# A change to a kernel

A Trainium2 kernel in raw Bass. Each change is traced through the code before it is run; then its result is given, and at the end why.

## The inputs

From the reference program:

~~~python
D_MODEL = 1024
BATCH = 1
SEQ = 512
DEPTH = 2
N_MIXERS = 2
S5_GROUP = 16
S5_GROUPS = D_MODEL // S5_GROUP
S5_STATE = 64
N_HEADS = 16
HEAD_DIM = D_MODEL // N_HEADS
IDX_HEADS = 8
IDX_DIM = 64
TOPK_MAX = 256
Q_BLOCK = 128
ROPE_THETA = 10000.0
D_FF = ((8 * D_MODEL // 3 + 255) // 256) * 256
N_S5 = (DEPTH + 1) // 2
N_DSA = DEPTH // 2
DSA_PROJ = 3 * D_MODEL + IDX_HEADS * IDX_DIM + IDX_DIM + IDX_HEADS
EPS = 1e-6
DEPTH_2 = 1
HEAD_DIM_2 = 64
MEM_LEN = 256
NORM_EPS = 1e-6
NEG = -1e30
SCALE = HEAD_DIM_2 ** -0.5
A_HEADS = 4
A_CONFIGS = ((128, 1), (512, 4), (2048, 16))
B_HEADS = 4
SB_BLOCK = 128
C_HEADS = 4
C_KV_HEADS = 2
C_WINDOW = 128
D_HEADS = 4
MOBA_BLOCK = 256
MOBA_TOPK = 3
MOBA_QCHUNK = 16
BAND_BLOCK = 128
REL_BUCKETS = 32
REL_MAX_DIST = 2048
A_BIAS_LO = 0
C_BIAS_LO = A_HEADS
D_BIAS_LO = A_HEADS + C_HEADS
REL_HEADS = A_HEADS + C_HEADS + D_HEADS
X_HEADS = 4
X_HEAD_DIM = 64
X_W = X_HEADS * X_HEAD_DIM
X_SCALE = X_HEAD_DIM ** -0.5
def setup_inputs(seed=0):
    out = dict(first_inputs(seed))
    for name, value in second_inputs(seed + 1).items():
        if name != "x":
            out[name + "_2"] = value
    return out
def setup_inputs(seed=0):
    import zlib
    import numpy as np
    out = dict(_drawn_inputs(seed))
    spreads = {}
    factors = {'s5_lambda_re': 8.0,
     'dsa_q_norm': 8.0,
     'dsa_k_norm': 8.0,
     'g_mix_2': 3.471,
     'g_group_2': 4.552,
     'sinks_2': 8.0,
     'g_cross_2': 8.0,
     'g_mem_2': 8.0,
     'g_mlp_2': 4.118,
     'g_final_2': 2.745}
    for name, (base, spread) in spreads.items():
        noise = np.random.default_rng([zlib.crc32(name.encode()), seed]).standard_normal(out[name].shape)
        drawn = base * np.exp(spread * noise) if base else spread * noise
        out[name] = jnp.asarray(drawn.astype(out[name].dtype))
    for name, factor in factors.items():
        out[name] = (out[name] * factor).astype(out[name].dtype)
    return out
~~~

## The kernel

This version passes the check below. Parts that the changes do not touch are left out, as marked.

~~~python
from contextlib import ExitStack
import numpy as np
import concourse.bass as bass
from concourse import mybir
F32 = mybir.dt.float32
F32R = mybir.dt.float32r
I32 = mybir.dt.int32
ALU = mybir.AluOpType
ACT = mybir.ActivationFunctionType
AX = mybir.AxisListType
P = 128
S = 512
D = 1024
TB = S // P
KT = D // P
EPS = 1e-6
NEG = -1e30
G, GH, GP = 64, 16, 64
CH = P // GH
NC = S // CH
# ... lines 21 to 23 left out
HD = 64
# ... lines 25 to 28 left out
DSA_W = 3 * D + NI * HD + HD + NI
# ... lines 30 to 38 left out
SLOT = 2048
GAINS = ["norm_mix0", "norm_mix1", "norm_ffn0", "norm_ffn1", "g_mix", "g_cross", "g_mem", "g_mlp", "g_group"]
def shape_constants():
    f = np.float32
    row, col = np.arange(P)[:, None], np.arange(P)[None, :]
    masks = np.stack([np.where(col <= row, 0, NEG), col >= row, col < row], 1).astype(f)
    inv = f(10000.0) ** (-np.arange(0, HD, 2, dtype=f) / f(HD))
    ang = np.arange(S, dtype=f)[:, None] * inv[None, :]
    cos, sin = np.cos(ang).astype(f), np.sin(ang).astype(f)
    rope = np.stack([np.concatenate([cos, cos], 1), np.concatenate([-sin, sin], 1)])
    rope = np.ascontiguousarray(rope.reshape(2, TB, P, HD).transpose(2, 0, 1, 3))
    dist = np.arange(BIAS_W) - (P - 1)
    n = np.maximum(dist, 0)
    big = 16 + (np.log(np.maximum(n, 1).astype(f) / f(16)) / f(np.log(128.0)) * f(16)).astype(np.int32)
    bucket = np.where(n < 16, n, np.minimum(big, BUCKETS - 1))
    times = np.where(dist >= 0, (n <= 128).astype(int) + (n % 4 == 0) + (n % 16 == 0), 0)
    basis = np.zeros((BUCKETS + 3, BIAS_W), f)
    basis[bucket, np.arange(BIAS_W)] = 1
    basis[BUCKETS] = np.where(times > 0, np.log(np.maximum(times, 1)), NEG)
    basis[BUCKETS + 1] = np.where((dist >= 0) & (dist < 128), 0, NEG)
    basis[BUCKETS + 2] = np.where(dist >= 0, 0, NEG)
    pick = np.zeros((3, NREL), f)
    pick[np.arange(NREL) // 4, np.arange(NREL)] = 1
    sign = np.where(np.arange(P) < GP, 1, -1).astype(f)[:, None]
    return {
        "c_ident": np.eye(P, dtype=f), "c_masks": masks, "c_rope": rope, "c_basis": basis, "c_pick": pick,
        "c_sign": sign,
    }
GLU_SLOT, GLU_SLOTS = 0, 8
FFN_SLOT = [8, 61]
FFN_DOWN = [4, 4, 4, 4, 4, 2]
DSA_SLOT = 42
WO_SLOT = 57
HIN_SLOT = 95
MEM_SLOT = 107
HOUT_SLOT = 109
XQ_SLOT = 113
XO_SLOT = 114
MLP_SLOT = [115, 131]
SLOTS = 147
FFN_TILE, HIN_TILE, MEM_TILE, XQ_TILE, MLP_TILE = [0, 22], 44, 52, 53, [54, 62]
GLU_PANEL, FFN_PANEL, DSA_PANEL, WO_PANEL, HIN_PANEL = 0, [4, 16], 6, 14, 18
MEM_PANEL, HOUT_PANEL, XO_PANEL, MLP_PANEL = 20, 21, 23, [25, 27]
FFN_HID, MLP_HID = [0, 22], [44, 52]
def program(nc, w, out):
    with ExitStack() as ctx:
        def sem(name):
            return ctx.enter_context(nc.semaphore(name))
        def fixed(name, shape, dt=F32):
            return ctx.enter_context(nc.sbuf_tensor(name, shape, dt))
        x_res = fixed("x_res", [P, TB, D])
        xT_hi = fixed("xT_hi", [P, KT, S], F32R)
        xT_lo = fixed("xT_lo", [P, KT, S], F32R)
        raw = fixed("raw", [P, 2, SLOT])
        w_hi = fixed("w_hi", [P, 2, SLOT], F32R)
        w_lo = fixed("w_lo", [P, 2, SLOT], F32R)
        arena = fixed("arena", [P, 2 * FT * S])
        spare = fixed("spare", [P, 3072])
        ident = fixed("ident", [P, P])
        masks = fixed("masks", [P, 3, P])
        sign = fixed("sign", [P, 1])
        gain_rows = fixed("gain_rows", [len(GAINS) * KT, P])
# ... lines 101 to 106 stand in the diff
        rstd = fixed("rstd", [P, 64])
        r8 = fixed("r8", [P, G])
        neg_max = fixed("neg_max", [P, 4])
        row_sum = fixed("row_sum", [P, 4])
        inv_sum = fixed("inv_sum", [P, 4])
        sinks = fixed("sinks", [P, 4])
        sinks_neg = fixed("sinks_neg", [P, 4])
        rope = fixed("rope", [P, 2, TB, HD])
        rope_q = fixed("rope_q", [P, 2, TB, HD])
        rope_k = fixed("rope_k", [P, 2, TB, HD])
        gain_qk = fixed("gain_qk", [P, 2, HD])
        head_ss = fixed("head_ss", [P, 3, 8])
        head_rs = fixed("head_rs", [P, 3, 8])
        w_idx = fixed("w_idx", [P, TB, NI])
        top = fixed("top", [P, 8])
        above = fixed("above", [P, 1])
        sink_e = fixed("sink_e", [P, 4])
        PS = ctx.enter_context(nc.psum_tensor("PS", [P, 8, 512], F32))
        KB = 1024
        region_at = {n: nc.lookup_mloc(t).addr for n, t in (
            ("arena", arena), ("spare", spare), ("x_hi", xT_hi), ("x_lo", xT_lo), ("w_hi", w_hi), ("w_lo", w_lo), ("raw", raw),
            ("x_res", x_res), ("rope_q", rope_q), ("rope_k", rope_k))}
        def place(name, where, at, shape, dt=F32):
            return nc.alloc_sbuf_tensor_at(name, shape, dt, offset=region_at[where] + at)
        u = place("u", "arena", 0, [NC, G, CH, GH])
        y = place("y", "arena", 0, [NC, NB, CH, P])
        xp = place("xp", "arena", 32 * KB, [NC, CH, D])
        tab_c = place("tab_c", "arena", 32 * KB, [P, G, NC])
        tab_s = place("tab_s", "arena", 48 * KB, [P, G, NC])
        b_n = place("b_n", "arena", 64 * KB, [P, G, GH])
        b_s = place("b_s", "arena", 68 * KB, [P, G, GH])
        c_n = place("c_n", "arena", 72 * KB, [P, G, GH])
        c_s = place("c_s", "arena", 76 * KB, [P, G, GH])
        decay = place("decay", "arena", 80 * KB, [P, GB, NC])
        tmp_b = place("tmp_b", "arena", 82 * KB, [P, GB, CH, GH])
        pw_r = place("pw_r", "spare", 0, [P, G, CH + 1])
        pw_i = place("pw_i", "spare", 2304, [P, G, CH + 1])
        pw_rs = place("pw_rs", "spare", 4608, [P, G, CH + 1])
        pw_is = place("pw_is", "spare", 6912, [P, G, CH + 1])
        uT = place("uT", "x_hi", 0, [P, G, NC])
        nat_b = place("nat_b", "x_lo", 0, [G, 3, GP, GH])
        nat_c = place("nat_c", "x_hi", 0, [P, NB, 3, GP])
        nat_l = place("nat_l", "x_lo", 12 * KB, [G, 2, 2, GP])
        out_a = [place("out_a0", "x_lo", 0, [P, GB, CH + 1, GH]), place("out_a1", "x_res", 8704, [P, GB, CH + 1, GH]),
                 place("out_a2", "raw", 8 * KB, [P, GB, CH + 1, GH])]
        out_b = place("out_b", "w_lo", 12 * KB, [P, GB, CH, GH])
        in_w = place("in_w", "x_lo", 4608, [P, GB, CH, GH])
        small = place("small", "w_hi", 0, [P, 32, G])
        in_t = place("in_t", "w_hi", 0, [P, GB, 2, GP])
        in_s = place("in_s", "w_hi", 4 * KB, [P, GB, 2, GP])
        taps = place("taps", "w_hi", 8 * KB, [P, GB, CH, GH])
        lag = place("lag", "w_hi", 12 * KB, [GH, GB, CH, GH])
        bar = place("bar", "w_lo", 0, [P, 2, G, GH])
        prod1 = place("prod1", "w_lo", 0, [P, G, NC // 4])
        prod2 = place("prod2", "w_lo", 4 * KB, [P, G, NC // 4])
        part1 = place("part1", "w_lo", 0, [P, GB, NC // 2])
        part2 = place("part2", "w_lo", 4 * KB, [P, GB, NC // 2])
        spin_p = place("spin_p", "spare", 9216, [P, 6, G])
        half_p = [place("half_p0", "x_lo", 8704, [P, (G - GB * POOL_TABLES) * NC // 4]), place("half_p1", "x_lo", 12 * KB, [P, (G - GB * POOL_TABLES) * NC // 4])]
        spin = place("spin", "rope_q", 0, [P, 6, G])
        v1 = place("v1", "w_lo", 0, [P, GB, NC])
        v2 = place("v2", "w_lo", 2 * KB, [P, GB, NC])
# ... lines 169 to 193 left out
        ki_raw = place("ki_raw", "spare", 0, [P, TB, HD + NI])
        relu_i = place("relu_i", "spare", 2 * KB, [P, 2, 512])
        ki_n = place("ki_n", "spare", 8 * KB, [P, TB, HD])
        ki_c = place("ki_c", "spare", 1152, [P, TB, HD])
        ki_st = place("ki_st", "spare", 9 * KB, [P, TB, 3, HD])
# ... lines 199 to 234 left out
        ld_x, ld_lam, ld_par, ld_rows, ld_const, ld_late, ld_res, stored = (
            sem("ld_x"), sem("ld_lam"), sem("ld_par"), sem("ld_rows"), sem("ld_const"), sem("ld_late"), sem("ld_res"), sem("stored"))
# ... lines 237 to 241 left out
        s5_par, s5_outa, s5_outb, s5_inw, s5_dec, s5_skip = sem("s5_par"), sem("s5_outa"), sem("s5_outb"), sem("s5_inw"), sem("s5_dec"), sem("s5_skip")
        s5_step, s5_spin, s5_tab, s5_half = sem("s5_step"), sem("s5_spin"), sem("s5_tab"), sem("s5_half")
        s5_lag, s5_lag_sb, s5_taps, s5_zero = sem("s5_lag"), sem("s5_lag_sb"), sem("s5_taps"), sem("s5_zero")
        s5_int, s5_int_sb, s5_v, s5_rot, s5_cz, s5_y, s5_gelu = (
            sem("s5_int"), sem("s5_int_sb"), sem("s5_v"), sem("s5_rot"), sem("s5_cz"), sem("s5_y"), sem("s5_gelu"))
        x_final = sem("x_final")
        ld_qk, qk_tables = sem("ld_qk"), sem("qk_tables")
        head_sq_done, head_sum, head_rstd, head_norm, head_sin, head_cos, head_done = (
            sem("head_sq_done"), sem("head_sum"), sem("head_rstd"), sem("head_norm"), sem("head_sin"), sem("head_cos"), sem("head_done"))
        head_t, head_t_sb = sem("head_t"), sem("head_t_sb")
        ki_squared = sem("ki_squared")
        ki_sq, ki_rs, ki_done, ki_t, ki_t_sb = sem("ki_sq"), sem("ki_rs"), sem("ki_done"), sem("ki_t"), sem("ki_t_sb")
        idx_dot, idx_relu, idx_sum, idx_chosen = sem("idx_dot"), sem("idx_relu"), sem("idx_sum"), sem("idx_chosen")
        q_padded, at_dot, at_logit, at_max, at_prob, at_turn, at_turn_sb, at_pv, at_inv, at_out = (
            sem("q_padded"), sem("at_dot"), sem("at_logit"), sem("at_max"), sem("at_prob"), sem("at_turn"),
            sem("at_turn_sb"), sem("at_pv"), sem("at_inv"), sem("at_out"))
        ld_bias, bias_row, bias_row_sb, bias_out, ld_bias_t = (
            sem("ld_bias"), sem("bias_row"), sem("bias_row_sb"), sem("bias_out"), sem("ld_bias_t"))
        grp_sq, grp_rstd, grp_norm = sem("grp_sq"), sem("grp_rstd"), sem("grp_norm")
        ld_mem, mem_sq, mem_rstd, mem_norm, ld_last = sem("ld_mem"), sem("mem_sq"), sem("mem_rstd"), sem("mem_norm"), sem("ld_last")
        gains_t, gains_sb = sem("gains_t"), sem("gains_sb")
        block = ctx.enter_context(nc.Block())
        def f32(ap):
            return ap.bitcast(F32)
        dsa_units = []
        for b in range(TB):
            for h in range(NH):
                mask = masks[:, 0, :] if b == 0 else chosen[:, BLK[b]:BLK[b] + P * (b + 1)]
                dsa_units.append((qT[:, h // 2, P * b:P * b + P], kT[:, h // 2, 0:P * (b + 1)], mask,
                                  [v_dsa[:, k, P * (h // 2):P * (h // 2) + P] for k in range(b + 1)], h % 2,
                                  o_nat[:, b, HD * h:HD * h + HD], None))
        def hybrid_units(group):
            q_at, k_at, rel, v, v_at = {"a": (0, 2, 0, v_ab, 0), "b": (4, 6, None, v_ab, 256),
                                        "c": (8, 10, 4, v_cd, 0), "d": (12, 14, 8, v_cd, 128)}[group]
            units = []
            for b in range(TB):
                for h in range(4):
                    first = max(0, b - 1) if group == "c" else 0
                    k_tile = (0, 1, 1, 0)[h] if group == "c" else h // 2
                    v_head = h // 2 if group == "c" else h
                    v_cols = slice(v_at + P * (v_head // 2), v_at + P * (v_head // 2) + P)
                    o_at = 256 * "abcd".index(group) + HD * h
                    units.append((hqk[:, q_at + h // 2, P * b:P * b + P],
                                  hqk[:, k_at + k_tile, P * first:P * (b + 1)],
                                  None if rel is None else bias[:, rel + h, 0:P * (b + 1 - first)][:, ::-1],
                                  [v[:, k, v_cols] for k in range(first, b + 1)], v_head % 2,
                                  o_nat[:, b, o_at:o_at + HD], h if group == "c" else None))
            return units
        soft_units = hybrid_units("a") + hybrid_units("c") + hybrid_units("d")
        stick_units = hybrid_units("b")
        mem_units = [(qxT[:, h // 2, P * b:P * b + P], kxT[:, h // 2, :], None,
                      [vx[:, m, P * (h // 2):P * (h // 2) + P] for m in range(2)], h % 2,
                      ox[:, b, HD * h:HD * h + HD], None)
                     for b in range(TB) for h in range(4)]
        DSA_UNIT, SOFT_UNIT, STICK_UNIT, MEM_UNIT = 0, 64, 112, 128
        def head_copied(e):
            return TB * (DSA_PANEL + 1 + (e >= TB)) + e + 1
        @block.sync
        def _(sp):
            for j, name in ((0, "s5_lambda_re"), (1, "s5_lambda_im")):
                for half in range(2):
                    sp.dma_start(nat_l[:, j, half, :], w[name][0]).then_inc(ld_lam, 16)
# ... lines 304 to 309 stand in the diff
            sp.dma_start(skip[:, :, :].rearrange("p g h -> p (g h)"), w["s5_d"][0:1, :].broadcast_to([GH, D])).then_inc(ld_rows, 16)
            def slot_free(g):
                sp.wait_ge(w_split, g - 1)
            def put(par, dst, src):
                sp.dma_start(dst, src).then_inc(w_raw[par], 16)
            def load_pair(par, a, b, n):
                v = raw[:, par, 0:KT * 2 * n].rearrange("p (k t n) -> p k t n", t=2, n=n)
                put(par, v[:, :, 0, :], a)
                put(par, v[:, :, 1, :], b)
            def load_rows(par, src, n):
                m = src.shape[1]
                v = raw[:, par, 0:m * n].rearrange("p (k n) -> p k n", n=n)
                put(par, v[:, 0:m // 2, :], src[:, 0:m // 2, :])
                put(par, v[:, m // 2:m, :], src[:, m // 2:m, :])
            def tiles(ap):
                return ap.rearrange("(k p) n -> p k n", p=P)
            glu = tiles(w["s5_w_glu"][0])
            for j in range(4):
                for k in range(0, KT, 4):
                    g = GLU_SLOT + 2 * j + k // 4
                    if g >= 2:
                        slot_free(g)
                    v = raw[:, g % 2, :].rearrange("p (k t n) -> p k t n", t=2, n=256)
                    put(g % 2, v[:, :, 0, :], glu[:, k:k + 4, 256 * j:256 * j + 256])
                    put(g % 2, v[:, :, 1, :], glu[:, k:k + 4, D + 256 * j:D + 256 * j + 256])
                    if g == 0:
                        sp.wait_ge(s5_zero, 1)
                        for b in range(NB):
                            sp.wait_ge(s5_lag_sb, b + 1)
                            if b >= 1:
                                sp.wait_ge(s5_y, b)
                            for s in range(CH):
                                sp.dma_start(taps[GH * s:GH * s + GH, :, s:CH, :].rearrange("p g t h -> p g (t h)"),
                                             lag[:, :, 0:CH - s, :].rearrange("p g t h -> p g (t h)")).then_inc(s5_taps, 16)
                if j == 0:
                    sp.wait_ge(s5_gelu, NB)
                    sp.dma_start(x_res[:, :, :], w["x"].rearrange("(b p) d -> p b d", p=P)).then_inc(ld_res, 16)
            def ffn_loads(layer):
                up = tiles(w["ffn_w_gate_up"][layer])
                down = tiles(w["ffn_w_down"][layer])
                g0 = FFN_SLOT[layer]
                with sp.Fori(0, FT // 2) as i:
                    for j in range(2):
                        slot_free(i * 2 + (g0 + j))
                        v = raw[:, (g0 + j) % 2, :].rearrange("p (k t n) -> p k t n", t=2, n=P)
                        put((g0 + j) % 2, v[:, :, 0, :], up[:, :, bass.ds(i * (2 * P) + j * P, P)])
                        put((g0 + j) % 2, v[:, :, 1, :], up[:, :, bass.ds(i * (2 * P) + (FF + j * P), P)])
                g0 += FT
                with sp.Fori(0, 2) as i:
                    k = 0
                    for j, m in enumerate(FFN_DOWN):
                        slot_free(i * len(FFN_DOWN) + (g0 + j))
                        load_rows((g0 + j) % 2, down[:, k:k + m, bass.ds(i * 512, 512)], 512)
                        k += m
            ffn_loads(0)
            def panel_loads(g0, src, n, kt=KT):
                for k in range(0, kt, 4):
                    slot_free(g0 + k // 4)
                    load_rows((g0 + k // 4) % 2, src[:, k:k + 4, :], n)
            w_in = tiles(w["dsa_w_in"][0])
            panel_loads(DSA_SLOT, w_in[:, :, 3 * D:3 * D + 512], 512)
# ... lines 371 to 377 left out
            sp.wait_ge(hid_done, FFN_HID[1] + FT + 2)
            sp.dma_start(basis[:, :], w["c_basis"]).then_inc(ld_bias, 16)
            sp.dma_start(table[0:BUCKETS, :], w["rel_table_2"]).then_inc(ld_bias, 16)
            sp.dma_start(table[BUCKETS:BUCKETS + 3, :], w["c_pick"]).then_inc(ld_bias, 16)
# ... lines 382 to 387 left out
            for j, c in enumerate((768, 1024, 1536)):
# ... lines 389 to 394 left out
            for j, c in enumerate((2048, 2304)):
# ... lines 396 to 413 left out
            sp.wait_ge(w_used, HIN_SLOT + 12)
            sp.dma_start(mem[:, :, :], w["mem_2"].rearrange("(b p) d -> p b d", p=P)).then_inc(ld_mem, 16)
# ... lines 416 to 421 left out
            sp.dma_start(g_last[:, :], w["g_final_2"].rearrange("(a d) -> a d", a=1).broadcast_to([P, D])).then_inc(ld_last, 16)
            up, down = tiles(w["w_up_2"][0]), tiles(w["w_down_2"][0])
            for part in range(MLP_PARTS):
                g0 = MLP_SLOT[part]
                with sp.Fori(0, MT // 4) as i:
# ... lines 427 to 432 left out
                with sp.Fori(0, 2) as i:
# ... lines 434 to 437 left out
            for tb in range(TB):
                sp.wait_ge(x_final, tb + 1)
                sp.dma_start(out[P * tb:P * tb + P, :], x_out[:, tb, :]).then_inc(stored, 16)
            sp.wait_ge(stored, 16 * TB)
        @block.gpsimd
        def _(pool):
# ... lines 444 to 452 left out
            pool.wait_ge(ld_const, 16 * 2)
            for half in range(2):
                link(pool.tensor_scalar(half_mask[:, half:half + 1], sign[:, :], 1.0 - 2 * half, 0.0, ALU.mult, ALU.max))
# ... lines 456 to 461 left out
            pool.tensor_tensor(skip[:, :, :], skip[:, :, :], ident[0:GH, 0:GH].unsqueeze(1).broadcast_to([GH, G, GH]), ALU.mult).then_inc(s5_skip, 1)
# ... lines 463 to 466 left out
            q_re, q_im = (small[:, i, :].unsqueeze(2).broadcast_to([P, G, GH]) for i in (15, 16))
# ... lines 468 to 474 left out
            def output_rest(b):
                gs = slice(GB * b, GB * b + GB)
                cn = c_n[:, gs, :].unsqueeze(2).broadcast_to([P, GB, CH, GH])
                cs = c_s[:, gs, :].unsqueeze(2).broadcast_to([P, GB, CH, GH])
                pr = pw_r[:, gs, 1:CH + 1].unsqueeze(3).broadcast_to([P, GB, CH, GH])
                pi = pw_is[:, gs, 1:CH + 1].unsqueeze(3).broadcast_to([P, GB, CH, GH])
# ... lines 481 to 486 left out
            def rotated(o_r, o_i, x_r, x_i, y_r, y_i, groups, n):
                y_r, y_i = (y.unsqueeze(2).broadcast_to([P, groups, n]) for y in (y_r, y_i))
# ... lines 489 to 559 left out
            def head_rsqrt(n):
# ... lines 561 to 563 left out
                rsqrt(head_rs[:, n % 2, :], head_ss[:, n % 2, :], 8, 1.0 / HD).then_inc(head_rstd, 1)
            def head_cosine(e, table, tb):
# ... lines 566 to 571 left out
                pool.tensor_tensor(head_c[:, e % 2, :].rearrange("p (h d) -> p h d", d=HD),
                                   head_n[:, e % 3, :].rearrange("p (h d) -> p h d", d=HD),
                                   table[:, 0, tb, :].unsqueeze(1).broadcast_to([P, 8, HD]), ALU.mult).then_inc(head_cos, 1)
            pool.wait_ge(qk_tables, 1)
            split_run(DSA_SLOT + 2, 1)
            for tb in range(TB):
                if tb == TB - 1:
                    split_run(DSA_SLOT + 3, 1)
                head_cosine(tb, rope, tb)
            split_run(DSA_SLOT + 4, 1)
            pool.wait_ge(ki_sq, 1)
            rsqrt(head_rs[:, 2, 0:TB], head_ss[:, 2, 0:TB], TB, 1.0 / HD).then_inc(ki_rs, 1)
# ... lines 584 to 594 left out
            split_run(DSA_SLOT + 13, 2)
            def invert_sum(units, u0, e):
                c, sink = slice(e % 4, e % 4 + 1), units[e][6]
                pool.wait_ge(at_prob, u0 + e + 1)
                if e >= 4:
                    pool.wait_ge(at_out, u0 + e - 3)
                if sink is not None:
                    link(pool.tensor_tensor(row_sum[:, c], row_sum[:, c], sink_e[:, c], ALU.add))
                pool.tensor_tensor(inv_sum[:, c], row_sum[:, c], minus_one[:, 0:1], ALU.pow).then_inc(at_inv, 1)
            def pad_queries(units, u0, first=0, last=None, soft=True):
                n = len(units)
                for t in range(first, n if last is None else last):
                    if soft and t >= 4:
                        invert_sum(units, u0, t - 4)
                    if u0 + t >= 4:
                        pool.wait_ge(at_dot, u0 + t - 3)
                    pool.tensor_tensor(q_pad[:, (u0 + t) % 4, :], units[t][0], half_mask[:, t % 2:t % 2 + 1].broadcast_to([P, P]),
                                       ALU.mult).then_inc(q_padded, 1)
                if soft and last is None:
                    for e in range(n - 4, n):
                        invert_sum(units, u0, e)
            pool.wait_ge(head_done, 5 * TB)
            pool.wait_ge(head_t_sb, 20)
            pad_queries(dsa_units, DSA_UNIT, 0, 4)
            split_run(WO_SLOT, 1)
            pad_queries(dsa_units, DSA_UNIT, 4, 44)
            split_run(WO_SLOT + 1, 1)
            pad_queries(dsa_units, DSA_UNIT, 44)
            split_run(WO_SLOT + 2, 3)
            norm_rstd(2)
            split_run(WO_SLOT + 5, 1)
            ffn_split(1)
            split_run(HIN_SLOT + 2, 10)
            pool.wait_ge(t_free, HIN_TILE + 10)
            pad_queries(soft_units, SOFT_UNIT, 0, 4)
            split_run(MEM_SLOT, 1)
            pad_queries(soft_units, SOFT_UNIT, 4, 14)
            split_run(MEM_SLOT + 1, 1)
            pad_queries(soft_units, SOFT_UNIT, 14)
            pad_queries(stick_units, STICK_UNIT, 0, 10, soft=False)
            pool.wait_ge(mem_sq, 2)
            rsqrt(rstd[:, 32:34], ssq[:, 32:34], 2, 1.0 / D).then_inc(mem_rstd, 1)
            pad_queries(stick_units, STICK_UNIT, 10, soft=False)
            pool.wait_ge(grp_sq, 4 * TB)
            rsqrt(rstd[:, 16:32], ssq[:, 16:32], 16, 1.0 / 256).then_inc(grp_rstd, 1)
            split_run(MEM_SLOT + 2, 2)
            split_run(HOUT_SLOT + 2, 3)
            norm_rstd(4)
            split_run(HOUT_SLOT + 5, 1)
            pool.wait_ge(t_free, XQ_TILE + 3)
            pad_queries(mem_units, MEM_UNIT)
            split_run(XQ_SLOT + 2, 1)
            norm_rstd(5)
            split_run(XO_SLOT + 2, 1)
            for part in range(MLP_PARTS):
                g0 = MLP_SLOT[part] + 2
                with pool.Fori(0, MT // 4) as i:
                    for j in range(2):
                        split_rest(i * 2 + (g0 + j), (g0 + j) % 2)
                split_run(g0 + MT // 2, MT // 2)
            norm_rstd(6)
        @block.scalar
# ... lines 657 to 673 stand in the diff
                steps[0] += 1
                act.wait_ge(a_step, steps[0])
            def square(first, last):
                act.wait_ge(ld_x, 16)
                for s in range(first, last):
                    if s >= 1:
                        act.wait_ge(s5_sq, s)
# ... lines 681 to 686 stand in the diff
            act.wait_ge(s5_nat, 3)
            act.activation(b_s[:, :, :].rearrange("p g h -> p h g"),
                           PS[:, 3:5, :].rearrange("p b (h g) -> p (b h) g", g=G), ACT.Copy).then_inc(s5_nat_sb, 1)
            square(0, 3)
            act.wait_ge(s5_ang, 1)
            act.activation(small[:, 12, :], small[:, 11, :], ACT.Sin).then_inc(s5_sin, 1)
            act.activation(small[:, 13, :], small[:, 11, :], ACT.Sin, scale=0.5).then_inc(s5_sin, 1)
            square(3, CH)
            act.wait_ge(s5_nat, 4)
            act.activation(c_n[:, :, :].rearrange("p g h -> p (g h)"), PS[:, 5:7, :].rearrange("p b n -> p (b n)"), ACT.Copy).then_inc(s5_nat_sb, 1)
            act.wait_ge(s5_nat, 5)
            act.activation(c_s[:, 0:G // 2, :].rearrange("p g h -> p (g h)"), PS[:, 7, :], ACT.Copy).then_inc(s5_nat_sb, 1)
            act.wait_ge(s5_nat, 6)
            act.activation(c_s[:, G // 2:G, :].rearrange("p g h -> p (g h)"), PS[:, 1, :], ACT.Copy).then_inc(s5_nat_sb, 1)
            act.wait_ge(gains_t, 1)
            act.activation(gains[:, :], PS[:, 0, 0:len(GAINS) * KT], ACT.Copy).then_inc(gains_sb, 1)
            act.wait_ge(s5_rstd, 1)
            for s in range(CH):
                act.activation(u[:, :, s, :], xp[:, s, :].rearrange("p (g h) -> p g h", h=GH), ACT.Copy,
                               scale=rstd[0:NC, s:s + 1]).then_inc(s5_u, 1)
            def gelu(b):
                act.wait_ge(s5_y, b + 1)
                act.activation(y[:, b, :, :].rearrange("p t (g h) -> p g t h", h=GH),
                               PS[0:NC, 6:8, :].rearrange("p b (g t h) -> p (b g) t h", t=CH, h=GH), ACT.Gelu_apprx_tanh).then_inc(s5_gelu, 1)
            def decay_out(b):
                if b >= 1:
                    act.wait_ge(s5_cz, b)
                act.activation(decay[:, :, 1:NC], r8[:, GB * b:GB * b + GB].unsqueeze(2).broadcast_to([P, GB, NC - 1]), ACT.Copy).then_inc(s5_dec, 1)
            def maps_out(b):
                act.wait_ge(s5_int, b + 1)
                if b >= 1:
                    act.wait_ge(s5_v, b)
                pt = PS[:, 2:4, :].rearrange("p b (g r q) -> p (b g) r q", r=2, q=GP)
                act.activation(in_t[:, :, :, :], pt, ACT.Copy)
                act.activation(in_s[:, :, 0, :], pt[:, :, 1, :], ACT.Copy)
                act.activation(in_s[:, :, 1, :], pt[:, :, 0, :], ACT.Copy, scale=-1.0).then_inc(s5_int_sb, 1)
                act.wait_ge(s5_lag, b + 1)
                if b >= 1:
                    act.wait_ge(s5_taps, 16 * CH * b)
                act.activation(lag[:, :, :, :].rearrange("p g t h -> p (g t h)"),
                               PS[0:GH, 0:2, :].rearrange("p b n -> p (b n)"), ACT.Copy).then_inc(s5_lag_sb, 1)
            act.wait_ge(s5_spin, 1)
            maps_out(0)
            for q in range(8):
                act.wait_ge(s5_ut, q + 1)
                act.activation(uT[:, GB * q:GB * q + GB, :].rearrange("p g c -> p (g c)"), PS[:, q, :], ACT.Copy).then_inc(s5_ut_sb, 1)
            decay_out(0)
            for b in range(1, NB):
                maps_out(b)
                decay_out(b)
                gelu(b - 1)
            def turn_hi(j0, n, gain=None, width=S, dst=xT_hi, view=None, banks=4, k0=0):
                for k in range(k0, n):
                    act.wait_ge(turned, j0 + k + 1)
                    o, i = dst[:, k, 0:width], PS[:, k % banks, 0:width]
                    if view:
                        o, i = view(o, i)
                    act.activation(o, i, ACT.Copy, scale=1.0 if gain is None else gains[:, gain * KT + k:gain * KT + k + 1]).then_inc(x_hi_done, 1)
            def round_slot(g, par, use):
                act.wait_ge(w_raw[par], use * 32)
                if not isinstance(g, int) or g >= 2:
                    act.wait_ge(w_used, g - 1)
                act.activation(w_hi[:, par, :], raw[:, par, :], ACT.Copy).then_inc(w_rounded, 1)
# ... lines 750 to 802 left out
            def head_turned(pi, dst, at):
                for j in range(4):
                    act.wait_ge(head_t, 4 * pi + j + 1)
                    act.activation(dst[:, at + j, :], PS[:, j, :], ACT.Copy).then_inc(head_t_sb, 1)
            g = DSA_SLOT
            round_run(g + 2, 1)
            for tb in range(TB):
# ... lines 810 to 814 left out
                act.activation(head_n[:, tb % 3, :], PS[:, 4 + tb, :], ACT.Copy).then_inc(n_free, 1)
            round_run(g + 4, 1)
            act.wait_ge(w_used, g + 3)
            act.activation(ki_raw[:, :, :], PS[:, 4:8, 0:HD + NI], ACT.Copy).then_inc(n_free, TB)
            act.wait_ge(n_free, TB * (DSA_PANEL + 3))
            act.activation(ki_c[:, :, :], ki_raw[:, :, 0:HD], ACT.Square).then_inc(ki_squared, 1)
            for j in range(4):
                round_run(g + 5 + 2 * j, 1)
                for tb in range(TB):
# ... lines 824 to 831 left out
                    act.activation(head_n[:, e % 3, :], PS[:, 4 + tb, :], ACT.Copy).then_inc(n_free, 1)
                if j == 0:
                    head_turned(0, qiT, 0)
                    for head in range(2):
                        act.wait_ge(ki_t, head + 1)
                        act.activation(kiT[head][:, :], PS[:, head, :], ACT.Copy).then_inc(ki_t_sb, 1)
                    for e in range(3 * NI):
# ... lines 839 to 842 left out
                        act.activation(relu_i[:, e % 2, 0:n], PS[:, e % 4, 0:n], ACT.Relu, scale=HD ** -0.5).then_inc(idx_relu, 1)
                else:
                    head_turned(j, qT if j < 3 else kT, (0, 0, 4, 0)[j])
            for j in range(2):
                round_run(g + 13 + 2 * j, 1)
                for tb in range(TB):
# ... lines 849 to 851 left out
                    act.activation(v_dsa[:, tb, 512 * j:512 * j + 512], PS[:, 4 + tb, :], ACT.Copy).then_inc(n_free, 1)
                if j == 0:
                    head_turned(4, kT, 4)
            def attend_act(units, u0, stick=False, late_slot=(None, 0)):
                n = len(units)
                for t in range(n + 3):
                    if t == late_slot[0]:
                        round_run(late_slot[1], 1)
                    if stick and t < n:
                        cols = units[t][1].shape[1]
# ... lines 862 to 873 left out
                    if 0 <= e < n:
                        cols = units[e][1].shape[1]
# ... lines 876 to 878 left out
                        act.activation(probT[:, e % 2, 0:cols], PS[:, 3 + e % 2, 0:cols], ACT.Copy).then_inc(at_turn_sb, 1)
                    if not stick and t < n:
                        cols, sink = units[t][1].shape[1], units[t][6]
# ... lines 882 to 884 left out
                        if sink is not None:
                            act.activation(sink_e[:, t % 4:t % 4 + 1], sinks[:, sink:sink + 1], ACT.Exp, bias=m)
# ... lines 887 to 911 left out
            def tiles_out(g, ti, dst, scale=1.0, width=S):
                pair = ti % 2
                act.wait_ge(t_first, ti + 1)
                act.activation(dst[:, 0, :], PS[:, 2 * pair, 0:width], ACT.Copy, scale=scale)
                act.wait_ge(w_used, g + 1)
                act.activation(dst[:, 1, :], PS[:, 2 * pair + 1, 0:width], ACT.Copy, scale=scale).then_inc(t_free, 1)
            for j in range(8):
                tiles_out(HIN_SLOT + j, HIN_TILE + j, hqk[:, 2 * j:2 * j + 2, :], HD ** -0.5 if j % 2 == 0 else 1.0)
                round_run(HIN_SLOT + j + 2, 1)
                if j == 0:
                    act.wait_ge(bias_row, 1)
                    act.activation(bias_v[:, 0:512], PS[0:NREL, 4, :], ACT.Copy)
                    act.activation(bias_v[:, 512:BIAS_W], PS[0:NREL, 5, 0:BIAS_W - 512], ACT.Copy).then_inc(bias_row_sb, 1)
# ... lines 925 to 930 left out
            for j, (dst, n) in enumerate(((v_ab, 512), (v_cd, 384))):
                g = HIN_SLOT + 8 + 2 * j
                round_run(g + 2, 1)
                for tb in range(TB):
                    panel_wait(HIN_PANEL + j, tb, g + 1)
                    act.activation(dst[:, tb, :], PS[:, 4 + tb, 0:n], ACT.Copy).then_inc(n_free, 1)
# ... lines 937 to 947 left out
            act.activation(vx[:, 0, :], PS[:, 4, 0:MEM], ACT.Copy)
            act.wait_ge(w_used, MEM_SLOT + 2)
            act.activation(vx[:, 1, :], PS[:, 5, 0:MEM], ACT.Copy).then_inc(n_free, TB)
# ... lines 951 to 956 left out
            tiles_out(XQ_SLOT, XQ_TILE, qxT, HD ** -0.5)
# ... lines 958 to 978 left out
        def _(dve):
# ... lines 980 to 1003 left out
            dve.wait_ge(ld_const, 16 * 2)
# ... lines 1005 to 1038 left out
            ts(pt(16), pt(16), sign[:, 0:1], None, ALU.mult).then_inc(s5_q, 1)
            qr = pt(15).unsqueeze(2).broadcast_to([P, G, GH])
            qi = pt(16).unsqueeze(2).broadcast_to([P, G, GH])
# ... lines 1042 to 1050 left out
            def cmul(o_r, o_i, x_r, x_i, y_r, y_i, n, s1, s2, groups=G):
                y_r, y_i = (y.unsqueeze(2).broadcast_to([P, groups, n]) for y in (y_r, y_i))
# ... lines 1053 to 1062 left out
            link(ts(pw_rs[:, :, :], pw_r[:, :, :], sign[:, 0:1], None, ALU.mult))
            ts(pw_is[:, :, :], pw_i[:, :, :], sign[:, 0:1], -1.0, ALU.mult, ALU.mult).then_inc(s5_par, 1)
# ... lines 1065 to 1094 left out
            def over_k(ap, b, n):
                return ap[:, GB * b:GB * b + GB, :].unsqueeze(2).broadcast_to([P, GB, n, GH])
            def output_map(b):
                o = out_a[b % 3]
                gs = slice(GB * b, GB * b + GB)
                p_re, p_im = (t[:, gs, 0:CH + 1].unsqueeze(3).broadcast_to([P, GB, CH + 1, GH]) for t in (pw_rs, pw_i))
# ... lines 1101 to 1106 left out
            def input_map(b):
                gs = slice(GB * b, GB * b + GB)
                p_re, p_im = (t[:, gs, 0:CH][:, :, ::-1].unsqueeze(3).broadcast_to([P, GB, CH, GH]) for t in (pw_r, pw_is))
# ... lines 1110 to 1173 left out
            dve.wait_ge(ld_late, 16 * 8)
# ... lines 1175 to 1213 left out
            dve.wait_ge(ld_qk, 16 * 4)
            for j, (dst, scale) in enumerate(((rope_q, HD ** -0.5), (rope_k, 1.0))):
                g = gain_qk[:, j, :].unsqueeze(1).broadcast_to([P, TB, HD])
                link(tt(dst[:, 0, :, :], rope[:, 0, :, :], g, ALU.mult))
                for half in range(2):
                    to, of = slice(32 * half, 32 * half + 32), slice(32 - 32 * half, 64 - 32 * half)
                    g = gain_qk[:, j, of].unsqueeze(1).broadcast_to([P, TB, 32])
                    link(tt(dst[:, 1, :, to], rope[:, 1, :, to], g, ALU.mult))
                if scale != 1.0:
                    link(ts(dst[:, :, :, :], dst[:, :, :, :], scale, None, ALU.mult))
            ts(sinks_neg[:, :], sinks[:, :], -1.0, None, ALU.mult).then_inc(qk_tables, 1)
            def swap_halves(ap):
                return ap.rearrange("p (h t d) -> p h t d", t=2, d=HD // 2)[:, :, ::-1, :]
            def head_sums(n):
# ... lines 1228 to 1230 left out
                dve.tensor_reduce(head_ss[:, n % 2, :], head_sq[:, n % 2, :].rearrange("p (h d) -> p h d", d=HD),
                                  AX.X, ALU.add).then_inc(head_sum, 1)
            def head_scale(n):
# ... lines 1234 to 1236 left out
                hn = head_n[:, e % 3, :].rearrange("p (h d) -> p h d", d=HD)
                tt(hn, hn, head_rs[:, n % 2, :].unsqueeze(2).broadcast_to([P, 8, HD]), ALU.mult).then_inc(head_norm, 1)
            def head_sine(e, table, tb):
# ... lines 1240 to 1246 left out
                sin = table[:, 1, tb, :].rearrange("p (t d) -> p t d", t=2).unsqueeze(1).broadcast_to([P, 8, 2, HD // 2])
                tt(stage[:, pi % 2, tb, :].rearrange("p (h t d) -> p h t d", t=2, d=HD // 2),
# ... lines 1249 to 1254 left out
            for t in range(TB + 1):
                if t < TB:
                    head_sine(t, rope, t)
# ... lines 1258 to 1261 left out
            ts(w_idx[:, :, :], ki_raw[:, :, HD:HD + NI], NI ** -0.5, None, ALU.mult)
            dve.wait_ge(ki_rs, 1)
            link(tt(ki_n[:, :, :], ki_raw[:, :, 0:HD], head_rs[:, 2, 0:TB].unsqueeze(2).broadcast_to([P, TB, HD]), ALU.mult))
            for half in range(2):
                to, of = slice(32 * half, 32 * half + 32), slice(32 - 32 * half, 64 - 32 * half)
                link(tt(ki_c[:, :, to], ki_n[:, :, of], rope[:, 1, :, to], ALU.mult))
            link(tt(ki_n[:, :, :], ki_n[:, :, :], rope[:, 0, :, :], ALU.mult))
# ... lines 1269 to 1284 left out
            def choose_rounds(b, first, last):
# ... lines 1286 to 1288 left out
                if first == 0:
                    link(tt(sc[:, n - P:n], sc[:, n - P:n], masks[:, 0, :], ALU.add))
# ... lines 1291 to 1294 left out
            def choose(b):
# ... lines 1296 to 1303 left out
                link(dve.tensor_tensor_scan(sn[:, 0:n], one[:, 0:1].broadcast_to([P, n]), eq[:, 0:n], 0.0, ALU.mult, ALU.add))
# ... lines 1305 to 1336 left out
            def attend_dve(units, u0, stick=False):
                n = len(units)
                for t in range(n + 3):
                    if t < n:
                        cols, add, sink = units[t][1].shape[1], units[t][2], units[t][6]
# ... lines 1342 to 1347 left out
                        if stick:
                            dve.wait_ge(at_logit, u0 + t + 1)
                            rest, diagonal = stay[t % 2][:, 0:cols], slice(cols - P, cols)
                            link(tt(rest[:, diagonal], rest[:, diagonal], masks[:, 1, :], ALU.max))
                            link(tt(lg[:, diagonal], lg[:, diagonal], masks[:, 2, :], ALU.mult))
                            dve.tensor_tensor_scan(rest[:, ::-1], rest[:, ::-1], one[:, 0:1].broadcast_to([P, cols]), 1.0,
# ... lines 1354 to 1370 left out
                    if e >= 0:
# ... lines 1372 to 1374 left out
                        if stick:
                            dve.tensor_copy(o, PS[:, 5 + e % 2, HD * half:HD * half + HD]).then_inc(at_out, 1)
                            continue
                        dve.wait_ge(at_inv, u0 + e + 1 - (len(stick_units) if u0 > STICK_UNIT else 0))
                        ts(o, PS[:, 5 + e % 2, HD * half:HD * half + HD], inv_sum[:, c], None, ALU.mult).then_inc(at_out, 1)
# ... lines 1380 to 1391 left out
            for tb in range(TB):
                y4 = o_nat[:, tb, :].rearrange("p (g n) -> p g n", g=4)
                tt(y4, y4, rstd[:, 16 + 4 * tb:20 + 4 * tb].unsqueeze(2).broadcast_to([P, 4, 256]), ALU.mult).then_inc(grp_norm, 1)
# ... lines 1395 to 1429 left out
        def _(pe):
            mm, tr = pe.matmul, pe.transpose
            id64 = ident[0:64, 0:64]
            pe.wait_ge(ld_const, 16 * 2)
# ... lines 1434 to 1437 left out
            pe.wait_ge(ld_par, 16 * 6)
# ... lines 1439 to 1453 left out
            pe.wait_ge(ld_late, 16 * 8)
            tr(PS[:, 0, 0:len(GAINS) * KT], gain_rows[:, :], ident[0:len(GAINS) * KT, 0:len(GAINS) * KT]).then_inc(gains_t, 1)
# ... lines 1456 to 1522 left out
            def three(o, wgt_hi, wgt_lo, x_hi, x_lo, weights_stay, first, last):
                for n, (a, c) in enumerate(((wgt_hi, x_hi), (wgt_lo, x_hi), (wgt_hi, x_lo))):
# ... lines 1525 to 1527 left out
            def n_slot(g, par, ni, ks, hi, lo, first, last, n=512, tbs=TB, inc=1, turns=None):
                pe.wait_ge(w_split, g + 1)
                for tb in range(tbs):
# ... lines 1531 to 1534 left out
                    for j, k in enumerate(ks):
# ... lines 1536 to 1585 left out
            def ffn_pe(layer, turns):
# ... lines 1587 to 1593 left out
                with pe.Fori(0, 2) as i:
                    k = 0
                    for j, n in enumerate(FFN_DOWN):
# ... lines 1597 to 1640 left out
            def attend_pe(units, u0, banks=None):
                n = len(units)
                for t in range(n + 3):
                    if t < n:
# ... lines 1645 to 1648 left out
                        mm(PS[:, t % 3, 0:k.shape[1]], q_pad[:, (u0 + t) % 4, :], k, start=True, stop=True).then_inc(at_dot, 1)
# ... lines 1650 to 1740 left out
_INS = ["x", "s5_lambda_re", "s5_lambda_im", "s5_log_dt", "s5_b_re", "s5_b_im", "s5_c_re", "s5_c_im", "s5_d", "s5_w_glu",
        "dsa_w_in", "dsa_q_norm", "dsa_k_norm", "dsa_w_o", "ffn_w_gate_up", "ffn_w_down", "norm_mix", "norm_ffn",
        "mem_2", "rel_table_2", "g_mix_2", "w_in_2", "g_group_2", "sinks_2", "w_out_2", "g_cross_2", "g_mem_2",
        "w_xq_2", "w_xkv_2", "w_xo_2", "g_mlp_2", "w_up_2", "w_down_2", "g_final_2"]
def kernel(**inputs):
# ... lines 1746 to 1749 left out
    for name, value in {**{n: inputs[n] for n in _INS}, **shape_constants()}.items():
# ... lines 1751 to 1754 left out
        w[name] = nc.dram_tensor(f"in_{name}", a.shape, mybir.dt.from_np(a.dtype), kind="ExternalInput").ap()
# ... lines 1756 to 1759 left out
~~~

## The check

Each version is built for the chip and then run in the instruction-level simulator with its race detector on. The run must end, and the outputs must be finite and agree with the reference within bounds. A version can fail by a data race, a semaphore race, a deadlock, NaN or inf, wrong values, a read of memory that it has not written, or a refusal by the build. The simulator fills memory that was never written with NaN and refuses most reads of bytes that still belong to an earlier tile.

## Change 1, to the kernel above

~~~diff
--- before.py
+++ after.py
@@ -101,6 +101,7 @@
         gains = fixed("gains", [P, len(GAINS) * KT])
         half_neg = fixed("half_neg", [P, 64])
         minus_one = fixed("minus_one", [P, 1])
+        warm = fixed("warm", [P, 1])
         half_mask = fixed("half_mask", [P, 2])
         one = fixed("one", [P, 1])
         ssq = fixed("ssq", [P, 64])
@@ -304,6 +305,7 @@
             sp.dma_start(small[:, 0, :], w["s5_log_dt"][0:1, :].broadcast_to([P, G])).then_inc(ld_lam, 16)
             for j, name in ((0, "s5_b_re"), (1, "s5_b_im"), (2, "s5_b_re")):
                 sp.dma_start(nat_b[:, j, :, :], w[name][0]).then_inc(ld_par, 16)
+            sp.dma_start(xp[:, :, :], w["x"].rearrange("(c s) d -> c s d", s=CH)).then_inc(ld_x, 16)
             for j, name in ((0, "s5_c_re"), (1, "s5_c_im"), (2, "s5_c_re")):
                 sp.dma_start(nat_c[:, :, j, :], w[name][0].rearrange("(b g) h p -> (g h) b p", g=GB)).then_inc(ld_par, 16)
             sp.dma_start(g_row[:, :], w["norm_mix"][0:1, :].broadcast_to([P, D])).then_inc(ld_rows, 16)
@@ -657,17 +659,8 @@
         def _(act):
             act.dma_start(ident[:, :], w["c_ident"]).then_inc(ld_const, 16)
             act.dma_start(sign[:, :], w["c_sign"]).then_inc(ld_const, 16)
-            act.dma_start(xp[:, :, :], w["x"].rearrange("(c s) d -> c s d", s=CH)).then_inc(ld_x, 16)
-            act.dma_start(masks[:, :, :], w["c_masks"]).then_inc(ld_late, 16)
-            row = 0
-            for name in ("norm_mix", "norm_ffn", "g_mix_2", "g_cross_2", "g_mem_2", "g_mlp_2", "g_group_2"):
-                n = w[name].shape[0] * KT
-                act.dma_start(gain_rows[row:row + n, :], w[name].rearrange("a (k p) -> (a k) p", p=P)).then_inc(ld_late, 16)
-                row += n
-            act.dma_start(rope[:, :, :, :], w["c_rope"]).then_inc(ld_qk, 16)
-            for j, name in enumerate(("dsa_q_norm", "dsa_k_norm")):
-                act.dma_start(gain_qk[:, j, :], w[name][0:1, :].broadcast_to([P, HD])).then_inc(ld_qk, 16)
-            act.dma_start(sinks[:, :], w["sinks_2"][0:1, :].broadcast_to([P, 4])).then_inc(ld_qk, 16)
+            act.wait_ge(ld_const, 16 * 2)
+            act.activation(warm[:, :], sign[:, :], ACT.Copy)
             steps = [0]
             def link(ins):
                 ins.then_inc(a_step, 1)
@@ -681,6 +674,16 @@
                     act.activation(junk[:, :], xp[:, s, :], ACT.Square, accum_out=ssq[0:NC, s:s + 1]).then_inc(s5_sq, 1)
             act.wait_ge(s5_nat, 1)
             act.activation(small[:, 1:3, :].rearrange("p a g -> p (a g)"), PS[:, 0, 0:2 * G], ACT.Copy).then_inc(s5_nat_sb, 1)
+            act.dma_start(masks[:, :, :], w["c_masks"]).then_inc(ld_late, 16)
+            row = 0
+            for name in ("norm_mix", "norm_ffn", "g_mix_2", "g_cross_2", "g_mem_2", "g_mlp_2", "g_group_2"):
+                n = w[name].shape[0] * KT
+                act.dma_start(gain_rows[row:row + n, :], w[name].rearrange("a (k p) -> (a k) p", p=P)).then_inc(ld_late, 16)
+                row += n
+            act.dma_start(rope[:, :, :, :], w["c_rope"]).then_inc(ld_qk, 16)
+            for j, name in enumerate(("dsa_q_norm", "dsa_k_norm")):
+                act.dma_start(gain_qk[:, j, :], w[name][0:1, :].broadcast_to([P, HD])).then_inc(ld_qk, 16)
+            act.dma_start(sinks[:, :], w["sinks_2"][0:1, :].broadcast_to([P, 4])).then_inc(ld_qk, 16)
             act.wait_ge(s5_nat, 2)
             act.activation(b_n[:, :, :].rearrange("p g h -> p h g"),
                            PS[:, 1:3, :].rearrange("p b (h g) -> p (b h) g", g=G), ACT.Copy).then_inc(s5_nat_sb, 1)
~~~

### Trace

1. The hunks in order.
 - Hunk 1: new SBUF tensor `warm`, [P, 1] fp32, placed between `minus_one` and `half_mask`.
 - Hunk 2: the `xp` load (`ld_x`, +16) is issued from sync, between the three `nat_b` loads and the three `nat_c` loads (`ld_par`).
 - Hunk 3: scalar loses the `xp` load, the `masks` load, seven gain loads (`ld_late`) and four `ld_qk` loads; it gains `act.wait_ge(ld_const, 16 * 2)` and a Copy of `sign` into `warm`.
 - Hunk 4: the `masks`, gain and `ld_qk` loads reappear after the `s5_nat >= 1` copy into `small[:, 1:3, :]`.

2. Space and layout. `warm` adds 4 bytes per partition, plus any padding. The `place` tensors derive from `nc.lookup_mloc(t).addr`, so every base follows its host tensor. Named hosts `x_hi`, `raw`, `arena`, `spare`, `w_hi`, `w_lo`, `x_res` are declared before `warm`; `rope_q` and `rope_k` come later and shift with their own addresses. The printed fixed tensors: x_res 16384, xT 2 × 16384, raw/w_hi/w_lo 3 × 16384, spare 12288, and arena 2·FT·512·4 with FT = 22 (D_FF 2816 / 128), 90112. That is 200704 bytes. The small ones: ident 512, masks 1536, sign 4, gain_rows 512, gains 288, half_neg 256, three one-column tensors, half_mask 8, ssq and rstd 512, r8 256, several 16-byte ones, rope, rope_q, rope_k 3 × 2048, gain_qk 512, head_ss/head_rs 192, w_idx 128. These come to about 10.9 KiB, so about 211.7 thousand bytes against about 208 KiB. The margin is about 1.2 KiB, and `warm` takes 4 bytes, or 32 if padded. Growth is tiny; the sum fits under the stated limit.

3. Counts. `ld_late`: masks 1 + gains 7 = 8, meeting `dve.wait_ge(ld_late, 16 * 8)` and the same wait on tensor. `ld_qk`: 1 + 2 + 1 = 4, meeting `16 * 4`. `ld_x`: one load, `wait_ge(ld_x, 16)`. `ld_par`: 3 + 3 = 6, full count at `16 * 6`. All are waits on the full total, so interleaving another DMA does not matter.

4. Could moving loads behind `s5_nat >= 1` close a cycle? Scalar waits `s5_nat >= 1`, which tensor produces after `pe.wait_ge(ld_const, 16 * 2)` and the left-out lines 1434 to 1437; the `ld_par` wait follows at 1437+1. The first transpose result, PS bank 0 with 2·G columns, is the lambda data, needing `ld_lam` from sync. Sync's loads come with no printed wait until the GLU loads at `slot_free(g)` for g ≥ 2. Tensor's `ld_late` wait sits at line 1454, after the `s5_nat` transposes that scalar copies earlier. Vector's `ld_late` wait is line 1174, after the S5 tables. Neither precedes `s5_nat` 1 as printed. No cycle appears.

5. Does anything read `masks`, `rope` or gain rows without those semaphores? Printed readers: `masks` in `choose_rounds` and sticks, after vector's wait at 1174; `gain_rows` after the tensor wait; `rope` and `sinks` after `ld_qk` on vector. Scalar reads `sinks` in `attend_act`, long after, and pool's `head_cosine` waits `qk_tables`. `sinks` on scalar arrives through `at_max`-type waits, in left-out lines; that path is unaltered, since the increments attach to the same DMAs.

6. Does the `xp` load write over something? `xp` is arena at 32 KB, 32 KB long: [NC = 64, 8, 1024] fp32, overlapping `tab_c` and `tab_s`. The writers of those tables must follow the reads of `xp`; the load still completes before `ld_x` passes, and scalar's `u` copies follow `s5_rstd`. It is the first use of the arena bytes. `b_n` at 64 KB lies past it. The source `w["x"]` is only read.

7. Is `warm` legal and ordered? `sign` is written by a DMA with `ld_const`. There are two increments, both awaited in full at 32 before the Copy. `sign` is [P, 1] fp32, all 128 partitions filled. Nothing printed reads `warm` and nothing else writes it. Pool, vector and tensor also only wait on `ld_const`, never clear it.

8. The next scalar neighbour: the Copy into `small[:, 1:3, :]` reads PS and writes `w_hi` bytes, disjoint from `warm`. Could the moved DMAs collide with that Copy? `masks`, `gain_rows`, `rope`, `gain_qk` and `sinks` are all `fixed`, separate from `w_hi`. No data dependency exists, so the DMA's lack of completion order relative to the Copy is harmless.

9. Could `ld_x` starve others? `square(0, 3)` waits 16 from sync, whose issue is unconditional. `small[:, 0, :]` and `nat_b` loads come earlier and do not depend on scalar.

10. No fault was found. The riskiest new access is the Copy reading `sign`, closed by `act.wait_ge(ld_const, 16 * 2)`; the riskiest delay is that of the `ld_late` loads, closed by the transposes preceding the `ld_late` wait on tensor. The change is expected to pass.

Verdict before the run: it passes the check (chance of passing: 93 in 100).

### Result

The version passed the check.

## Why change 1 passed

A near version failed with a semaphore race:

~~~text
SemaphoreRace: Activation (I-2365) waits for semaphore $126 ld_par >= 48, which can be met by SP (I-154) (incremented it to 16), SP (I-155) (incremented it to 32), SP (I-156) (incremented it to 48) and also by SP (I-158) (incremented it to 64), SP (I-159) (incremented it to 80), SP (I-160) (incremented it to 96): on hardware the wait may pass after either.
~~~

From that version to this one:

~~~diff
--- before.py
+++ after.py
@@ -662,15 +662,4 @@
             act.wait_ge(ld_const, 16 * 2)
             act.activation(warm[:, :], sign[:, :], ACT.Copy)
-            act.wait_ge(ld_par, 16 * 3)
-            act.dma_start(masks[:, :, :], w["c_masks"]).then_inc(ld_late, 16)
-            row = 0
-            for name in ("norm_mix", "norm_ffn", "g_mix_2", "g_cross_2", "g_mem_2", "g_mlp_2", "g_group_2"):
-                n = w[name].shape[0] * KT
-                act.dma_start(gain_rows[row:row + n, :], w[name].rearrange("a (k p) -> (a k) p", p=P)).then_inc(ld_late, 16)
-                row += n
-            act.dma_start(rope[:, :, :, :], w["c_rope"]).then_inc(ld_qk, 16)
-            for j, name in enumerate(("dsa_q_norm", "dsa_k_norm")):
-                act.dma_start(gain_qk[:, j, :], w[name][0:1, :].broadcast_to([P, HD])).then_inc(ld_qk, 16)
-            act.dma_start(sinks[:, :], w["sinks_2"][0:1, :].broadcast_to([P, 4])).then_inc(ld_qk, 16)
             steps = [0]
             def link(ins):
@@ -686,4 +675,14 @@
             act.wait_ge(s5_nat, 1)
             act.activation(small[:, 1:3, :].rearrange("p a g -> p (a g)"), PS[:, 0, 0:2 * G], ACT.Copy).then_inc(s5_nat_sb, 1)
+            act.dma_start(masks[:, :, :], w["c_masks"]).then_inc(ld_late, 16)
+            row = 0
+            for name in ("norm_mix", "norm_ffn", "g_mix_2", "g_cross_2", "g_mem_2", "g_mlp_2", "g_group_2"):
+                n = w[name].shape[0] * KT
+                act.dma_start(gain_rows[row:row + n, :], w[name].rearrange("a (k p) -> (a k) p", p=P)).then_inc(ld_late, 16)
+                row += n
+            act.dma_start(rope[:, :, :, :], w["c_rope"]).then_inc(ld_qk, 16)
+            for j, name in enumerate(("dsa_q_norm", "dsa_k_norm")):
+                act.dma_start(gain_qk[:, j, :], w[name][0:1, :].broadcast_to([P, HD])).then_inc(ld_qk, 16)
+            act.dma_start(sinks[:, :], w["sinks_2"][0:1, :].broadcast_to([P, 4])).then_inc(ld_qk, 16)
             act.wait_ge(s5_nat, 2)
             act.activation(b_n[:, :, :].rearrange("p g h -> p h g"),
~~~

The fragile point is what holds back the twelve deferred loads on the scalar queue: `masks`, seven gain loads, and four counted by `ld_qk`.

In the near version `act.wait_ge(ld_par, 16 * 3)` preceded them. Six loads increment `ld_par`, three `nat_b` and three `nat_c`, and no wait separates the groups. The message lists SP I-154 to I-156 and also I-158 to I-160 as able to meet 48. The Trainium skill's DMA page agrees: DMA completion is not FIFO per issuing engine, and a load's 16 arrives in parts.

The rule, from the message: a wait below the full total races when either of two different sets of unordered increments can meet it. In the passing version that wait is gone. The loads follow `act.wait_ge(s5_nat, 1)` and the copy into `small[:, 1:3, :]`. The printed `ld_par` wait, `pe.wait_ge(ld_par, 16 * 6)`, needs all 96. The waits on `ld_const`, `ld_x`, `ld_late` and `ld_qk` likewise ask for full totals: 32, 16, 128 and 64.

The refused wait guarded only loads into separate `fixed` buffers, so passing early would likely change timing and not data; not run on a chip.

Reading `sign` for `warm` is covered by `act.wait_ge(ld_const, 16 * 2)`.

The trace in hindsight. Step 3 decided it: it counted `ld_par` as 3 + 3 and found every printed wait on the full total, which the near version's wait for 48 was not.

Step 2 is false in "about 10.9 KiB": the small tensors listed and the remaining printed ones add to 11004 bytes with `warm`, about 10.75 KiB; the total of 211708 bytes fits its other figure.

Step 4 is false in "no printed wait until the GLU loads at `slot_free(g)` for g ≥ 2": `sp.wait_ge(s5_zero, 1)` stands in the g = 0 trip, still after every load discussed.

Step 5 is incomplete in its printed readers of `masks`: `dsa_units` also takes `masks[:, 0, :]` for block 0, which `attend_dve` unpacks as `add`, likewise after vector's wait at line 1174.

Steps 4 and 10 rested on left-out tensor and vector lines for the absence of a cycle. The pass settles that doubt and the space doubt in the build and simulator.

To carry over. When a change delays loads behind a DMA semaphore, count every increment of that semaphore: a wait for part of the total, with the other DMAs unordered, can be met by the wrong ones. Wait for the full total or on another producer's semaphore, or order the other DMAs after the wait or after the counted increments.
